# A change to a kernel

A Trainium2 kernel in raw Bass. Each change is traced through the code before it is run; then its result is given, and at the end why.

## The inputs

From the reference program:

~~~python
D_MODEL = 1024
BATCH = 1
SEQ = 1024
DEPTH = 1
N_META = 16
BLOCK = 128
SB_HEADS = 8
SB_HEAD_DIM = 64
SB_WIDTH = SB_HEADS * SB_HEAD_DIM
HG_HEADS = 4
HG_EXPAND = 128
HG_HEAD_DIM = 128
HG_F_WIDTH = HG_HEADS * HG_EXPAND
HG_WIDTH = HG_HEADS * HG_HEAD_DIM
MIX_WIDTH = SB_WIDTH + HG_WIDTH
IN_WIDTH = 3 * SB_WIDTH + 2 * HG_F_WIDTH + 2 * HG_WIDTH
D_FF = -(-8 * D_MODEL // (3 * 256)) * 256
RMS_EPS = 1e-6
kernel_name = "hymba_stickbreak_hgrn2_hybrid"
_drawn_inputs = setup_inputs
def setup_inputs(seed: int = 0) -> dict:
    key = jax.random.key(seed)
    ks = jax.random.split(key, 16)
    f32 = jnp.float32
    nrm = lambda k, shape, s: jax.random.normal(k, shape, f32) * s
    return {
        "x": nrm(ks[0], (BATCH, SEQ, D_MODEL), 1.0),
        "meta_tokens": nrm(ks[1], (N_META, D_MODEL), 1.0),
        "norm1_g": 1.0 + nrm(ks[2], (DEPTH, D_MODEL), 0.02),
        "w_in": nrm(ks[3], (DEPTH, D_MODEL, IN_WIDTH), D_MODEL ** -0.5),
        "sb_norm_g": 1.0 + nrm(ks[4], (DEPTH, SB_WIDTH), 0.02),
        "hg_norm_g": 1.0 + nrm(ks[5], (DEPTH, HG_WIDTH), 0.02),
        "hg_lb_logits": nrm(ks[6], (DEPTH + 1, HG_F_WIDTH), 0.5),
        "w_out": nrm(ks[7], (DEPTH, MIX_WIDTH, D_MODEL), MIX_WIDTH ** -0.5),
        "norm2_g": 1.0 + nrm(ks[8], (DEPTH, D_MODEL), 0.02),
        "w_gate": nrm(ks[9], (DEPTH, D_MODEL, D_FF), D_MODEL ** -0.5),
        "w_up": nrm(ks[10], (DEPTH, D_MODEL, D_FF), D_MODEL ** -0.5),
        "w_down": nrm(ks[11], (DEPTH, D_FF, D_MODEL), D_FF ** -0.5),
        "final_norm_g": 1.0 + nrm(ks[12], (D_MODEL,), 0.02),
    }
def setup_inputs(seed=0):
    import zlib
    import numpy as np
    out = dict(_drawn_inputs(seed))
    spreads = {}
    factors = {'sb_norm_g': 4.888, 'hg_norm_g': 7.726, 'norm2_g': 4.975, 'final_norm_g': 2.889}
    for name, (base, spread) in spreads.items():
        noise = np.random.default_rng([zlib.crc32(name.encode()), seed]).standard_normal(out[name].shape)
        drawn = base * np.exp(spread * noise) if base else spread * noise
        out[name] = __import__('jax').numpy.asarray(drawn.astype(out[name].dtype))
    for name, factor in factors.items():
        out[name] = (out[name] * factor).astype(out[name].dtype)
    return out
~~~

## The kernel

This version passes the check below. Parts that the changes do not touch are left out, as marked.

~~~python
import concourse.bass as bass
from concourse import mybir
from contextlib import ExitStack
F32 = mybir.dt.float32
F32R = mybir.dt.float32r
BF16 = mybir.dt.bfloat16
I32 = mybir.dt.int32
ALU = mybir.AluOpType
ACT = mybir.ActivationFunctionType
P = 128
D = 1024
SEQ = 1024
META = 16
L = SEQ + META
KT = D // P
TT = SEQ // P
# ... lines 17 to 28 left out
HALF = 512
UNIT = 4
LEVELS = [1, 2, 4, 8, 16, 32, 64]
class Signal:
    def __init__(self, sem, credit=0):
        self.sem, self.credit = sem, credit
    def done(self, n):
        return n + self.credit
# ... lines 37 to 40 left out
PIECES = []
# ... lines 42 to 45 left out
OFFSETS = {1: L - 272, 2: 512}
def place_of(n):
    _, b, lo, hi, _, _ = PIECES[n]
    off = OFFSETS.get(b, 0)
    return slice(off + lo, off + hi)
# ... lines 51 to 55 left out
PER_PAIR = len(PIECES) // 4
def key_tiles(lo, hi):
    tiles = [(META + P * j, j) for j in range(TT) if lo <= META + P * j < hi]
    return tiles + ([(0, TT)] if lo == 0 else [])
# ... lines 60 to 62 left out
HEAD_USES = ["a0", "a1", "a2", "b0", "b1", "b2", "bt0", "bt1", "bm", "q0", "q1", "g0", "g1"]
# ... lines 64 to 66 left out
THIRDS = [slice(0, 352), slice(352, 704), slice(704, L)]
FIRST_USES = ["a0", "b0", "a1", "b1", "a2", "b2"] + HEAD_USES[6:]
USES = [(j, u) for j in range(8) for u in (FIRST_USES if j == 0 else HEAD_USES if j < 4 else
                                 PAIR_USES if j == 4 else NEXT_USES if j == 5 else LATE_USES)]
USE = {ju: n for n, ju in enumerate(USES)}
# ... lines 72 to 87 left out
for _pair, _fill in enumerate((FIRST_FILL, LATER_FILL, LATER_FILL)):
    for _m, _parts in _fill.items():
        FILL.setdefault(_pair * PER_PAIR + _m, []).extend((5 + _pair, _part) for _part in _parts)
# ... lines 91 to 111 left out
def hybrid_layer(nc, x, meta, norm1_g, w_in, sb_g, hg_g, lb_logits, w_out, norm2_g,
# ... lines 113 to 121 left out
    with ctx:
        def sb(name, shape, dt=F32, stack=ctx):
            return stack.enter_context(nc.sbuf_tensor(name, shape, dt))
# ... lines 125 to 153 left out
        with ExitStack() as heads:
            mixed = sb("mixed", [P, KT, SEQ], stack=heads)
            bq = sb("bq", [P, 2, SEQ], stack=heads)
# ... lines 157 to 180 left out
            with ExitStack() as at:
                beta = sb("beta", [P, 2, 2, L], stack=at)
                probs = sb("probs", [P, 2, 2, L], stack=at)
                probs_t = sb("probs_t", [P, 2, HALF], stack=at)
# ... lines 185 to 240 left out
        def bank(n, w=HALF, rows=P):
            return ps[0:rows, n * HALF:n * HALF + w]
# ... lines 243 to 246 left out
        KEY_HALVES = [slice(0, P // 2), slice(P // 2, P)]
# ... lines 248 to 273 left out
        p_done, p_evac = signal("p_done"), signal("p_evac")
# ... lines 275 to 293 left out
        pt_first, pt_second = signal("pt_first"), signal("pt_second")
# ... lines 295 to 325 left out
        class Norm:
            def __init__(self, name, src, dst, square, a_hi, a_lo):
                self.a_hi, self.a_lo = a_hi, a_lo
                self.src, self.dst, self.square = src, dst, square
                self.summed, self.rooted = signal(name + "_summed"), signal(name + "_rooted")
                self.inverted, self.normed = signal(name + "_inverted"), signal(name + "_normed", 2)
                self.turned = signal(name + "_turned", 2)
                self.hi, self.lo = signal(name + "_hi"), signal(name + "_lo", 4)
            def cols(self, t, rows):
                return META_COLS if rows == META else bass.ts(t, P)
            def stats(self, act, t, s, rows=P):
                act.wait_ge(self.normed.sem, self.normed.free(t + 1))
                nc.scalar.activation(self.square[0:rows, s], self.src(t, s, rows), ACT.Square,
                                     accum_out=ssq[0:rows, s:s + 1]).then_inc(self.summed.sem, 1)
                act.wait_ge(self.summed.sem, self.summed.done(t + 1))
                nc.scalar.activation(std[0:rows, s:s + 1], ssq[0:rows, s:s + 1], ACT.Sqrt,
                                     scale=1.0 / D, bias=eps[0:rows]).then_inc(self.rooted.sem, 1)
            def high(self, act, t, s, rows=P):
                act.wait_ge(self.turned.sem, self.turned.done(t + 1))
                for b in range(2):
                    src = bank(2 * s + b).rearrange("p (k t) -> p k t", k=4)[:, :, 0:rows]
                    nc.scalar.activation(self.a_hi[:, 4 * b:4 * b + 4, self.cols(t, rows)], src, ACT.Copy)\
                        .then_inc(self.hi.sem, 1)
            def scale(self, dve, t, s, rows=P):
                dve.wait_ge(self.rooted.sem, self.rooted.done(t + 1))
                nc.vector.reciprocal(rstd[0:rows, s:s + 1], std[0:rows, s:s + 1]).then_inc(self.inverted.sem, 1)
                dve.wait_ge(self.inverted.sem, self.inverted.done(t + 1))
                dve.wait_ge(self.turned.sem, self.turned.free(t + 1))
                nc.vector.scalar_tensor_tensor(self.dst[0:rows, s], self.src(t, s, rows), rstd[0:rows, s:s + 1],
                                               gain[0:rows], ALU.mult, ALU.mult).then_inc(self.normed.sem, 1)
            def low(self, dve, t, s, rows=P):
                for b in range(2):
                    dve.wait_ge(self.hi.sem, self.hi.done(2 * t + b + 1))
                    src = bank(2 * s + b).rearrange("p (k t) -> p k t", k=4)[:, :, 0:rows]
                    c = self.cols(t, rows)
# ... lines 361 to 363 left out
            def transposes(self, pe, t, s, rows=P):
                pe.wait_ge(self.normed.sem, self.normed.done(t + 1))
                pe.wait_ge(self.lo.sem, self.lo.free(2 * t + 2))
                for k in range(KT):
                    last = nc.tensor.transpose(bank(2 * s + k // 4)[:, (k % 4) * P:(k % 4) * P + rows],
                                               self.dst[0:rows, s, k * P:(k + 1) * P], ident[0:rows, 0:rows])
                last.then_inc(self.turned.sem, 1)
        def rows_of(t):
            return P if t < TT else META
        n1 = Norm("n1", lambda t, s, rows: x_in[:, t, :] if t < TT else x_meta[:], x_norm, x_sq, act_hi, act_lo)
        def load_chunk(sp, name):
# ... lines 375 to 378 left out
            dst = w_raw[:].rearrange("p (k n) -> p k n", k=KT)
# ... lines 380 to 382 left out
            elif kind == "B" and j >= 4:
                parts = [(dst, w_in_v[:, :, SBQ + (j - 4) * P:SBQ + (j - 2) * P])]
            else:
                two = {"A": (HGF, HGI), "B": (HGQ, HGG)}[kind] if j < 4 else (SBK, SBV)
                parts = [(dst[:, :, b * P:(b + 1) * P], w_in_v[:, :, c + j % 4 * P:c + (j % 4 + 1) * P])
# ... lines 388 to 391 left out
        def copy_part(name, c):
            return nc.scalar.activation(slots[slot_of(name)][0][:, c], w_raw[:, c], ACT.Copy)
# ... lines 394 to 412 left out
        def bank_of(n):
            return (5, 7)[n % 2] if USES[n][0] < 5 else 7
        def project(pe, j, u, piece=None):
# ... lines 416 to 421 left out
            if not piece:
                back = 2 if USES[n][0] < 5 else 1
                if n >= back:
                    pe.wait_ge(p_evac.sem, p_evac.done(n - back + 1))
                    if j == 5 and u == "a0":
                        pe.wait_ge(p_evac.sem, p_evac.done(n))
# ... lines 428 to 441 left out
            elif kind == "bt":
                pe.wait_ge(p_evac.sem, p_evac.done(USE[j, "b2"] + 1))
# ... lines 444 to 450 left out
        def evacuate(act, j, u):
# ... lines 452 to 460 left out
            elif kind == "a":
                own = min(cols.stop, SEQ) - cols.start
                last = nc.scalar.activation(bf[:, par, META + cols.start:META + cols.start + own],
                                            bank(b, own), ACT.Copy)
                if own < w:
                    last = nc.scalar.activation(bf[:, par, 0:META], bank(b, w)[:, own:], ACT.Copy)
            elif kind in ("b", "bt"):
                last = nc.scalar.activation(bv[:, par, cols], bank(b, w), ACT.Copy)
            elif kind == "bm":
                last = nc.scalar.activation(bv_meta[0:META, par], bank(b, P, META), ACT.Copy)
            elif kind == "q":
                last = nc.scalar.activation(bq[:, par, cols], bank(b), ACT.Copy)
# ... lines 473 to 478 left out
            last.then_inc(p_evac.sem, 1)
        def right(ap, h):
            return ap.rearrange("p (b two j) -> p b two j", two=2, j=h)[:, :, 1, :]
        def unit_scores(pe, n):
# ... lines 483 to 495 left out
            for c in range(UNIT):
                cc = slice(half * HALF + c * P, half * HALF + (c + 1) * P)
                for rows in KEY_HALVES:
                    nc.tensor.matmul(bank(0)[rows, c * P:(c + 1) * P],
                                     bk[:, par, cc.start + rows.start:cc.start + rows.stop], bq[:, par, cc],
                                     start=True, stop=True)
            for l, h in enumerate(LEVELS):
                for c in range(UNIT):
# ... lines 504 to 506 left out
                    for rows in KEY_HALVES:
                        last = nc.tensor.matmul(bank(1 + l // 2)[rows, a:a + P // 2], keys[:, rows],
# ... lines 509 to 527 left out
        def unit_sums(pe, n):
            pe.wait_ge(h_square.sem, h_square.done(n + 1))
            for c in range(UNIT):
                for rows in QUARTERS:
                    last = nc.tensor.matmul(bank(4)[rows, 2 * P + c:2 * P + c + 1],
                                            (kd_nat, scores)[n % 2][:, c * P + rows.start:c * P + rows.stop],
# ... lines 534 to 590 left out
        def recurrence_scalar(act):
            def keys(n):
# ... lines 593 to 597 left out
                nc.scalar.activation(kd_nat[:], bank(6), ACT.Copy).then_inc(k_nat.sem, 1)
            def outputs(n):
# ... lines 600 to 603 left out
                nc.scalar.activation(mixed[:, MIX_HG + head, X_PARTS[half]], bank(0), ACT.Copy)\
# ... lines 605 to 611 left out
            for h in range(-1, HG_HEADS):
# ... lines 613 to 633 left out
                if j < HG_HEADS:
                    act.wait_ge(meta_turned.sem, meta_turned.done(j + 1))
                    nc.scalar.activation(meta_rows[:], bank(6, P, META), ACT.Copy).then_inc(meta_nat.sem, 1)
# ... lines 637 to 646 left out
        def tree_steps(dve, n):
            head, half = UNITS[n]
            cols = X_PARTS[half]
            q, f, k = bq[:, head % 2, cols], bf[:, head % 2, cols], bk[:, head % 2, cols]
# ... lines 651 to 684 left out
        def recurrence_vector(dve):
            def place(n):
# ... lines 687 to 705 left out
                for m, h in enumerate(LEVELS):
                    dst = right(scores[:], h)
                    src = masked[:, m * 2 * P:(m + 1) * 2 * P].rearrange("p (a j) -> p a j", j=h)
                    dve.wait_ge(placed.sem, placed.done(12 * n + 5 + m))
                    nc.vector.tensor_tensor(dst, dst, src, ALU.add).then_inc(placed.sem, 1)
# ... lines 711 to 720 left out
                                                   bank(6)[:, c * P:(c + 1) * P], ALU.mult, ALU.add)\
                        .then_inc(advanced.sem, 1)
                dve.wait_ge(advanced.sem, advanced.done(4 * n + 4))
            def invert(n):
                dve.wait_ge(h_root.sem, h_root.done(n + 1))
                c = slice(4 * (n % 2), 4 * (n % 2) + 4)
                nc.vector.reciprocal(inv[:, c], root[:, c]).then_inc(h_inv.sem, 1)
            def widen(n):
                dve.wait_ge(h_inv.sem, h_inv.done(n + 1))
                dve.wait_ge(h_sum.sem, h_sum.done(n + 1))
                dve.wait_ge(grown.sem, grown.done(n + 1 + (1 - n % 2)))
                c = slice(4 * (n % 2), 4 * (n % 2) + 4)
                nc.vector.tensor_copy((kd_nat, scores)[n % 2][:].rearrange("p (c t) -> p c t", c=UNIT),
                                      inv[:, c].unsqueeze(2).to_broadcast([P, UNIT, P])).then_inc(h_wide.sem, 1)
            def finish(n):
                head, half = UNITS[n]
                m = mixed[:, MIX_HG + head, X_PARTS[half]]
                dve.wait_ge(h_spread.sem, h_spread.done(n + 1))
                nc.vector.scalar_tensor_tensor(m, m, hgg[:, head:head + 1], bank(1 + n % 2), ALU.mult, ALU.mult)\
                    .then_inc(h_scaled.sem, 1)
                dve.wait_ge(h_scaled.sem, h_scaled.done(n + 1))
                nc.vector.tensor_tensor(m, m, gate_buf[head % 2][:, X_PARTS[half]], ALU.mult)\
                    .then_inc(h_mixed.sem, 1)
            def prepare(j):
                par = j % 2
                dve.wait_ge(p_evac.sem, p_evac.done(USE[j, "a2"] + 1))
                nc.vector.tensor_scalar(bf[:, par], bf[:, par], one_minus[:, j:j + 1], lower[:, j:j + 1],
                                        ALU.mult, ALU.add)
                nc.vector.tensor_scalar(bk[:, par], bk[:, par], one_minus[:, j:j + 1], None, ALU.mult)\
                    .then_inc(gates.sem, 1)
                dve.wait_ge(gates.sem, gates.done(j + 1))
                if j:
                    dve.wait_ge(meta_turned.sem, meta_turned.done(j))
                nc.vector.memset(meta_decay[:, META - 1:META], 1.0)
                nc.vector.tensor_tensor_scan(meta_decay[:, 0:META - 1][:, ::-1], bf[:, par, SEQ + 1:L][:, ::-1],
                                             ones[:, 0:META - 1], 1.0, ALU.mult, ALU.mult).then_inc(meta_k.sem, 1)
                dve.wait_ge(meta_k.sem, meta_k.done(2 * j + 1))
                nc.vector.tensor_tensor(meta_decay[:, META:], bk[:, par, SEQ:L], meta_decay[:, 0:META],
                                        ALU.mult).then_inc(meta_k.sem, 1)
                dve.wait_ge(p_evac.sem, p_evac.done(USE[j, "q1"] + 1))
                tree_steps(dve, 2 * j)
            dve.wait_ge(fills.sem, 1)
            for h in range(-1, HG_HEADS):
                j = h + 1
                if h >= 0:
                    low_chunk(dve, ("B", j))
                    place(2 * h)
                    tree_steps(dve, 2 * h + 1)
                    invert(2 * h)
                low_chunk(dve, ("A", j + 1))
                if h >= 0:
                    place(2 * h + 1)
                    widen(2 * h)
                if j < HG_HEADS:
                    prepare(j)
                    dve.wait_ge(meta_grown.sem, meta_grown.done(j + 1))
                    if j:
                        dve.wait_ge(o_done.sem, o_done.done(2 * j))
                    nc.vector.tensor_copy(state[:, 0], bank(6, P)).then_inc(started.sem, 1)
                if h >= 0:
                    invert(2 * h + 1)
                    widen(2 * h + 1)
                    finish(2 * h)
                for half in range(2):
                    if j < HG_HEADS:
                        n = USE[j, f"g{half}"]
                        g = gate_buf[j % 2][:, X_PARTS[half]]
                        dve.wait_ge(p_evac.sem, p_evac.done(n + 1))
                        nc.vector.tensor_tensor(g, g, bank(bank_of(n)), ALU.mult).then_inc(g_silu.sem, 1)
                if h >= 0:
                    if h == HG_HEADS - 1:
                        dve.wait_ge(g_silu.sem, g_silu.done(2 * HG_HEADS))
                    finish(2 * h + 1)
        NP = len(PIECES)
        SCALAR_COPIES = range(3 * PER_PAIR, NP - 2)
        def filling(n):
            for j, part in FILL.get(n, []):
                u, _, piece = part.partition(".")
                yield j, u, int(piece) if piece else None
        def tiles_of(n):
# ... lines 801 to 810 stand in the diff
                kv, w = pair % 2, hi - lo
                if b == 0:
                    pe.wait_ge(p_evac.sem, p_evac.done(USE[4 + pair, "q0" if pair else "q1"] + 1))
                if b == 4 and hi == width and pair:
                    pe.wait_ge(p_evac.sem, p_evac.done(USE[4 + pair, "q1"] + 1))
                if n >= 2:
                    pe.wait_ge(sig_done.sem, 2 * (n - 1))
                if n - 4 in SUMS_AT:
                    pe.wait_ge(s_root.sem, SUMS_AT[n - 4] + 1)
                if n - 2 in SUMS_AT:
                    head_norm_tensor(pe, SUMS_AT[n - 2], "sums", bank(n % 2)[:, HALF - 8:HALF])
                for q in QUARTERS:
                    for par in range(2):
                        rows = slice(64 * par, 64 * par + 64)
                        last = nc.tensor.matmul(bank(2 * par + n % 2, w)[q],
                                                bq[rows, kv, b * P + q.start:b * P + q.stop],
                                                bf[rows, kv, lo:hi], start=True, stop=hi < width)
                if hi == width:
                    for par in range(2):
                        last = nc.tensor.matmul(bank(2 * par + n % 2, w)[:, w - P:w], ident_bf[:], hidden_bf[:],
                                                start=False, stop=True)
# ... lines 832 to 844 stand in the diff
            def values(n):
                pair, b, lo, hi, width, _ = PIECES[n]
                tiles = tiles_of(n)
                pe.wait_ge(pt_first.sem, n + 1)
                pe.wait_ge(pt_second.sem, n + 1)
                e = 2 * pair + b // 4
                if hi == width and b % 4 == 0 and pair:
                    pe.wait_ge(p_evac.sem, p_evac.done(USE[4 + pair, "bt1" if b else "bm"] + 1))
                if hi == width and b % 4 == 0 and e:
                    pe.wait_ge(av_evac.sem, av_evac.done(e))
                for i, (_, t) in enumerate(tiles):
                    for par in range(2):
# ... lines 857 to 863 stand in the diff
            project(pe, HG_HEADS + 1, "q0")
            pe.wait_ge(h_mixed.sem, h_mixed.done(2 * HG_HEADS))
            score(0)
            score(1)
            for n in range(NP):
                if n + 2 < NP:
                    score(n + 2)
                if n in SPREAD_AT:
# ... lines 872 to 880 stand in the diff
                    project(pe, *f)
            values(NP - 1)
        def head_norm_tensor(pe, e, step, psum):
            if step == "sums":
                pe.wait_ge(s_square.sem, s_square.done(e + 1))
                for c in range(UNIT):
                    for rows in QUARTERS:
                        last = nc.tensor.matmul(psum[rows, 2 * c:2 * c + 2],
                                                squares[:, c * P + rows.start:c * P + rows.stop],
                                                ones_pair[:], start=True, stop=True)
                last.then_inc(s_sum.sem, 1)
            else:
                pe.wait_ge(s_wide.sem, s_wide.done(e + 1))
                for c in range(UNIT):
                    last = nc.tensor.transpose(psum[:, c * P:(c + 1) * P], spread[:, c * P:(c + 1) * P], ident[:])
                last.then_inc(s_spread.sem, 1)
        def kept_of(e):
            return kept[:, 8 * (e - 5):8 * (e - 5) + 8]
        WIDE = {5: spread, 6: squares, 7: probs_t[:, 0]}
        SPREAD_BANK = {5: 4, 6: 6, 7: 7}
        def last_norms_scalar(act):
            act.wait_ge(s_sum.sem, s_sum.done(8))
            nc.scalar.activation(kept_of(7), bank(7, 8), ACT.Sqrt, scale=1.0 / SB_DIM, bias=eps).then_inc(s_root.sem, 1)
            nc.scalar.activation(kept[:, 0:16], kept[:, 0:16], ACT.Sqrt, scale=1.0 / SB_DIM, bias=eps)\
                .then_inc(s_root.sem, 1)
        def last_norms_widen(dve):
            dve.wait_ge(s_root.sem, s_root.done(9))
            nc.vector.reciprocal(kept, kept).then_inc(s_inv.sem, 1)
            dve.wait_ge(s_inv.sem, s_inv.done(6))
            for e in LAST_HALVES:
                nc.vector.tensor_copy(WIDE[e].rearrange("p (c t) -> p c t", c=2 * UNIT),
                                      kept_of(e).unsqueeze(2).to_broadcast([P, 2 * UNIT, SB_DIM]))\
                    .then_inc(s_wide.sem, 1)
        def last_norms_tensor(pe):
            for n, e in enumerate(LAST_HALVES):
                pe.wait_ge(s_wide.sem, s_wide.done(5 + n + 1))
                for c in range(UNIT):
                    last = nc.tensor.transpose(bank(SPREAD_BANK[e])[:, c * P:(c + 1) * P],
                                               WIDE[e][:, c * P:(c + 1) * P], ident[:])
                last.then_inc(s_spread.sem, 1)
        def last_norms_finish(dve):
            dve.wait_ge(av_evac.sem, av_evac.done(8))
            for n, e in enumerate(LAST_HALVES):
                m = mixed[:, e // 2, X_PARTS[e % 2]]
                dve.wait_ge(s_spread.sem, s_spread.done(5 + n + 1))
                nc.vector.scalar_tensor_tensor(m, m, sbg[:, e // 2:e // 2 + 1], bank(SPREAD_BANK[e]),
                                               ALU.mult, ALU.mult).then_inc(s_mixed.sem, 1)
        def head_norm_scalar(act, e, psum):
            act.wait_ge(s_sum.sem, s_sum.done(e + 1))
            if e >= 5:
                nc.scalar.activation(kept_of(e), psum, ACT.Copy).then_inc(s_root.sem, 1)
                return
            if e:
                act.wait_ge(s_inv.sem, s_inv.done(e))
            nc.scalar.activation(root[:, 8:16], psum, ACT.Sqrt, scale=1.0 / SB_DIM, bias=eps)\
                .then_inc(s_root.sem, 1)
        def head_norm_widen(dve, e):
            dve.wait_ge(s_root.sem, s_root.done(e + 1))
            if e:
                dve.wait_ge(s_spread.sem, s_spread.done(e))
            nc.vector.reciprocal(inv[:, 8:16], root[:, 8:16]).then_inc(s_inv.sem, 1)
            dve.wait_ge(s_inv.sem, s_inv.done(e + 1))
            nc.vector.tensor_copy(spread.rearrange("p (c t) -> p c t", c=2 * UNIT),
                                  inv[:, 8:16].unsqueeze(2).to_broadcast([P, 2 * UNIT, SB_DIM]))\
                .then_inc(s_wide.sem, 1)
        def head_norm_finish(dve, e, psum):
            m = mixed[:, e // 2, X_PARTS[e % 2]]
            dve.wait_ge(s_spread.sem, s_spread.done(e + 1))
            dve.wait_ge(av_evac.sem, av_evac.done(e + 1))
            nc.vector.scalar_tensor_tensor(m, m, sbg[:, e // 2:e // 2 + 1], psum, ALU.mult, ALU.mult)\
                .then_inc(s_mixed.sem, 1)
        SPLITS = [(4 + t, half) for t in range(4) for half in range(2)] + \
            [(0, 0), (0, 1), (1, 0), (1, 1), (2, 0), (3, 0), (2, 1), (3, 1)]
        SPLIT_AT = {3 * PER_PAIR + 3 + i: SPLITS[2 * i:min(2 * i + 2, 13)] for i in range(7)}
        def split_scalar(act, t, half):
            if t < 4:
                e = 2 * t + half
                act.wait_ge(s_mixed.sem, s_mixed.done(e + 1 if e < 5 else 6 + LAST_HALVES.index(e)))
            act.wait_ge(p_done.sem, p_done.done(len(USES)))
            nc.scalar.activation(tok_hi[:, t, X_PARTS[half]], mixed[:, t, X_PARTS[half]], ACT.Copy)\
                .then_inc(m_hi.sem, 1)
        def split_vector(dve, t, half):
            dve.wait_ge(m_hi.sem, m_hi.done(SPLITS.index((t, half)) + 1))
            nc.vector.tensor_tensor(tok_lo[:, t, X_PARTS[half]], mixed[:, t, X_PARTS[half]],
                                    tok_hi[:, t, X_PARTS[half]].bitcast(F32), ALU.subtract).then_inc(m_lo.sem, 1)
        CHUNK_AT = {10: ("A", 6), PER_PAIR: ("B", 6), PER_PAIR + 13: ("A", 7), 2 * PER_PAIR + 13: ("O", 0)}
        def attention_scalar(act):
            def sigmoids(n):
                pair, b, lo, hi, width, buf = PIECES[n]
                w, cols = hi - lo, place_of(n)
                act.wait_ge(z_done.sem, z_done.done(n + 1))
                if last_user(n) is not None:
                    act.wait_ge(t_done.sem, t_done.done(2 * last_user(n) + 2))
                for par in range(2):
                    nc.scalar.activation(beta[:, par, buf, cols], bank(2 * par + n % 2, w), ACT.Sigmoid,
                                         scale=-SB_SCALE).then_inc(beta_done.sem, 1)
                for par in range(2):
                    nc.scalar.activation(probs[:, par, buf, cols], bank(2 * par + n % 2, w), ACT.Sigmoid,
                                         scale=SB_SCALE).then_inc(sig_done.sem, 1)
            def out_evac(e):
                act.wait_ge(av_done.sem, av_done.done(e + 1))
                if e:
                    act.wait_ge(s_sum.sem, s_sum.done(e))
                nc.scalar.activation(squares, bank(5), ACT.Square).then_inc(s_square.sem, 1)
                nc.scalar.activation(mixed[:, e // 2, X_PARTS[e % 2]], bank(5), ACT.Copy).then_inc(av_evac.sem, 1)
            def evacuate_filled(n):
                for j, u, piece in filling(n):
                    if piece != 0:
                        evacuate(act, j, u)
            evacuate(act, HG_HEADS + 1, "q0")
            act.wait_ge(h_mixed.sem, h_mixed.done(2 * HG_HEADS))
            sigmoids(0)
            sigmoids(1)
            for n in range(NP):
                if n + 2 < NP:
# ... lines 996 to 1004 stand in the diff
                if n - 1 in HALF_ENDS:
                    out_evac(HALF_ENDS.index(n - 1))
                for part in range(2):
                    if n - part in CHUNK_AT:
                        high_chunk(act, CHUNK_AT[n - part], None, part)
                for t, half in SPLIT_AT.get(n, []):
                    split_scalar(act, t, half)
            out_evac(7)
        def attention_vector(dve):
            def weigh(n):
                pair, b, lo, hi, width, buf = PIECES[n]
                a, z = place_of(n).start, place_of(n).stop
                for par in range(2):
                    c = beta[:, par, buf, a:z][:, ::-1]
                    dve.wait_ge(beta_done.sem, beta_done.done(2 * n + par + 1))
                    if hi == width:
                        begin = 1.0
                    else:
                        dve.wait_ge(scanned.sem, scanned.done(2 * (n - 1) + par + 1))
                        begin = beta[:, par, buf, z:z + 1]
                    nc.vector.tensor_tensor_scan(c, c, ones[:, 0:1].to_broadcast([P, hi - lo]),
                                                 begin, ALU.mult, ALU.mult).then_inc(scanned.sem, 1)
                end = z if hi < width else z - 1
                for par in range(2):
                    dve.wait_ge(scanned.sem, scanned.done(2 * n + par + 1))
                    dve.wait_ge(sig_done.sem, sig_done.done(2 * n + par + 1))
                    p_ = probs[:, par, buf, a:end]
                    nc.vector.tensor_tensor(p_, p_, beta[:, par, buf, a + 1:end + 1], ALU.mult)\
                        .then_inc(w_done.sem, 1)
            dve.wait_ge(h_mixed.sem, h_mixed.done(2 * HG_HEADS))
            weigh(0)
            weigh(1)
            for n in range(NP):
                w = len(tiles_of(n))
                if n in SPREAD_AT:
# ... lines 1040 to 1046 stand in the diff
                    weigh(n + 2)
                for part in range(2):
                    if n - 1 - part in CHUNK_AT:
                        low_chunk(dve, CHUNK_AT[n - 1 - part], part)
                for t, half in SPLIT_AT.get(n, []):
                    split_vector(dve, t, half)
        with nc.Block() as blk:
            @blk.sync
            def _(sp):
                for t in range(TT):
                    sp.dma_start(x_in[:, t], x2[t * P:(t + 1) * P, :]).then_inc(x_came[t].sem, 16)
                    if t == 3:
                        load_chunk(sp, ("A", 0))
                sp.dma_start(x_meta[:], meta).then_inc(x_came[TT].sem, 16)
                for name, _, _ in CHUNKS[1:]:
                    load_chunk(sp, name)
                load_chunk(sp, ("O", 2))
                load_chunk(sp, ("O", 3))
                def load_raw(n):
                    src = w_gate_v if n % 2 == 0 else w_up_v
                    sp.dma_start(raw[n % 2].rearrange("p (k n) -> p k n", k=KT),
                                 src[:, :, bass.ts(n // 2, CW)]).then_inc(raw_came[n % 2].sem, 16)
                def spill_h(t):
                    sp.wait_ge(o_add.sem, o_add.done(ADD_NO[t, 1] + 1))
                    sp.dma_start(h_spill[t * P:(t + 1) * P, :], h_res[:, t, :]).then_inc(x_came[t].sem, 16)
                def store_f(n):
                    j = n // 2
                    for i in (0, 3, 2, 1):
                        row, half = 2 * j + i // 2, i % 2
                        sp.wait_ge(weighed[i].sem, weighed[i].done(n + 1))
                        sp.dma_start(f_spill[row * P:(row + 1) * P, X_PARTS[half]], gated_unit(j, i))\
                            .then_inc(f_stored[4 * (j % 2) + i].sem, 16)
                def load_down(q):
                    half, f = q // FF_TILES, q % FF_TILES
                    if q >= 3:
                        sp.wait_ge(fd_lo.sem, fd_lo.done(q - 2))
                    sp.wait_ge(f_stored[4 * (f // 2 % 2) + 2 * (f % 2) + half].sem, 16 * (f // 4 + 1))
                    sp.dma_start(f_raw[q % 3], f_spill[f * P:(f + 1) * P, X_PARTS[half]])\
                        .then_inc(fd_came[q % 3].sem, 16)
                    if q >= 4:
                        sp.wait_ge(wd_lo.sem, wd_lo.done(q - 3))
                    sp.dma_start(down_raw[q % 4], w_down[0][f * P:(f + 1) * P, :]).then_inc(wd_came[q % 4].sem, 16)
                sp.wait_ge(w_low.sem, w_low.done(CHUNK_NO["O", 3] + 1))
                load_raw(0)
                for t in range(2):
                    spill_h(t)
                sp.wait_ge(n2_normed.sem, n2_normed.done(2))
                sp.wait_ge(x_came[0].sem, 32)
                sp.wait_ge(x_came[1].sem, 32)
                load_raw(1)
                for t in range(2, TT):
                    spill_h(t)
                for n in range(2, CHUNKS_GU):
                    sp.wait_ge(block_lo.sem, block_lo.done(LAST[n - 2] + 1))
                    load_raw(n)
                    if n % 2:
                        store_f(n - 2)
                sp.wait_ge(block_lo.sem, block_lo.done(LAST[CHUNKS_GU - 2] + 1))
                load_down(0)
                for w in weighed:
                    sp.wait_ge(w.sem, w.done(CHUNKS_GU - 1))
                load_down(1)
                sp.wait_ge(block_lo.sem, block_lo.done(len(PRODUCTS)))
                load_down(2)
                load_down(3)
                store_f(CHUNKS_GU - 1)
                def store_out(t):
                    sp.wait_ge(e_norm.sem, e_norm.done(t + 1))
                    sp.dma_start(out2[t * P:(t + 1) * P, :], out_stage[t % 2]).then_inc(stored[t % 2].sem, 16)
                for q in range(4, 2 * FF_TILES):
                    if q == FF_TILES + TAIL:
                        for t in range(4):
                            store_out(t)
                    load_down(q)
                for t in range(4, TT):
                    store_out(t)
                for st in stored:
                    sp.wait_ge(st.sem, 16 * TT // 2)
            @blk.gpsimd
            def _(pool):
# ... lines 1127 to 1131 left out
                with nc.allow_non_contiguous_dma(reason="a gain for each partition"):
                    for dst, src in ((sbg, sb_g[0]), (hgg, hg_g[0]), (logit0, lb_logits[0]), (logit1, lb_logits[1])):
                        pool.dma_start(dst, src.rearrange("(t p) -> p t", p=P)).then_inc(consts.sem, 16)
# ... lines 1135 to 1155 left out
                pool.wait_ge(n1.turned.sem, n1.turned.done(TT + 1))
# ... lines 1157 to 1173 left out
            def _(act):
# ... lines 1175 to 1206 left out
                high_chunk(act, ("O", 2), (t_done, 2 * NP))
                act.wait_ge(m_lo.sem, 16)
                high_chunk(act, ("O", 3), (t_done, 2 * NP))
                def block_high(m):
# ... lines 1211 to 1228 left out
                    nc.scalar.activation(ring(m)[0].rearrange("p (k n) -> p k n", k=UNIT), src, ACT.Copy)\
                        .then_inc(block_hi.sem, 1)
                def hold_p1(n):
# ... lines 1232 to 1234 left out
                    nc.scalar.activation(held[n % 2][0], bank(SETS[n % 2][0]), ACT.Copy).then_inc(p1_held.sem, 1)
                def hold_p5(n):
# ... lines 1237 to 1239 left out
                    nc.scalar.activation(held[n % 2][2], bank(SETS[n % 2][2]), ACT.Copy).then_inc(p5_held.sem, 1)
                def hold_u2(n):
# ... lines 1242 to 1244 left out
                    nc.scalar.activation(held[n % 2][1], bank(SETS[n % 2][0]), ACT.Copy).then_inc(u2_held.sem, 1)
# ... lines 1246 to 1269 left out
                def high(t):
# ... lines 1271 to 1273 left out
                    for b, k in enumerate((K0, K1)):
                        if b or t < UNIT:
                            nc.scalar.activation(tok_hi[:, k, t * P:(t + 1) * P],
                                                 bank(2 * (t % 2) + b).rearrange("p (k n) -> p k n", k=UNIT),
                                                 ACT.Copy).then_inc(y_high.sem, 1)
                        nc.scalar.activation(turned_rows(t)[:, X_PARTS[b]], bank(2 * (t % 2) + b), ACT.Copy)\
                            .then_inc(y_kept.sem, 1)
                def high_t1(t):
                    act.wait_ge(t1_ready.sem, t1_ready.done(t + 1))
                    late = slice(HALF + t * P, HALF + (t + 1) * P)
                    nc.scalar.activation(tok_hi[:, K0, late], Y11[:, t].rearrange("p (k n) -> p k n", k=UNIT),
                                         ACT.Copy).then_inc(t1_high.sem, 1)
                def high_t(src, hi_, ready, done, t):
                    act.wait_ge(ready.sem, ready.done(t + 1))
                    nc.scalar.activation(hi_[:, :, t * P:(t + 1) * P], src[:, t].rearrange("p (k n) -> p k n", k=UNIT),
                                         ACT.Copy).then_inc(done.sem, 1)
# ... lines 1290 to 1360 left out
                def f_high(q):
# ... lines 1362 to 1366 left out
                    nc.scalar.activation(ring(len(PRODUCTS) + q)[0], f_raw[q % 3], ACT.Copy).then_inc(fd_hi.sem, 1)
                def down_high(q):
# ... lines 1369 to 1375 left out
                    nc.scalar.activation(tok_hi[:, q % 8, :], down_raw[q % 4], ACT.Copy).then_inc(wd_hi.sem, 1)
# ... lines 1377 to 1721 left out
            def _(pe):
                pe.sem_inc(n1.turned.sem, 2)
                pe.wait_ge(filled.sem, 2)
                for step in (0, 1, 2, 3, "a0", 4, 5, "b0", 6, 7, "a1", 8, "b1", "a2", "b2"):
                    if isinstance(step, int):
                        n1.transposes(pe, step, step % 2, rows_of(step))
                    else:
                        tiles = min(TT + 1, -(-THIRDS[int(step[1])].stop // P))
                        pe.wait_ge(n1.lo.sem, n1.lo.done(2 * tiles))
# ... lines 1731 to 1759 left out
                pe.wait_ge(pt_first.sem, NP)
                pe.wait_ge(pt_second.sem, NP)
# ... lines 1762 to 1915 left out
~~~

## The check

Each version is built for the chip and then run in the instruction-level simulator with its race detector on. The run must end, and the outputs must be finite and agree with the reference within bounds. A version can fail by a data race, a semaphore race, a deadlock, NaN or inf, wrong values, a read of memory that it has not written, or a refusal by the build. The simulator fills memory that was never written with NaN and refuses most reads of bytes that still belong to an earlier tile. The race detector takes semaphore waits and drains, with what follows from them, as order. Queue order serves between TensorE's matmuls and transposes, except in the row-tile case below; on another engine it does not order a compute instruction's write after an earlier compute instruction's read, whatever the distance. It also counts as data races, when nothing orders them, two engines on one PSUM bank and 32-partition quadrant, reads included; two matmuls from different row tiles of one tiling mode into one bank and quadrant; and two Pool instructions in which different Q7 cores both read or both write the same 16 partitions, the cores being counted from each operand's start partition. A wait on an engine's compute instruction covers its earlier compute instructions. Most reads of SBUF or PSUM bytes last written under another tensor's name are refused, padding included.

## Change 1, to the kernel above

~~~diff
--- before.py
+++ after.py
@@ -801,10 +801,19 @@
             return key_tiles(PIECES[n][2], PIECES[n][3])
         FILLED_BY = {n: USE[last[-1][0], last[-1][1].partition(".")[0]]
                      for n in SPREAD_AT for last in [[f for m in range(n) for f in FILL.get(m, [])]] if last}
-        def turned(q, tiles=UNIT):
-            return bank(4 + 2 * q, tiles * P).rearrange("p (i h q) -> p i h q", h=2, q=P // 2)
-        def turned_to(q, tiles):
-            return probs_t[:, :, 0:tiles * P].rearrange("p h (i q) -> p i h q", q=P)[:, :, :, KEY_HALVES[q]]
+        ROTATED = 3 * PER_PAIR + 4
+        EARLY = range(ROTATED + 1, NP - 2)
+        TURNED_BANKS = [4, 6, 7]
+        def turned_bank(n, q):
+            return TURNED_BANKS[(2 * (n - ROTATED) + q) % 3] if n >= ROTATED else 4 + 2 * q
+        def turned(n, q, tiles=UNIT):
+            return bank(turned_bank(n, q), tiles * P).rearrange("p (i h q) -> p i h q", h=2, q=P // 2)
+        def keys_of(n):
+            if n > ROTATED and (n - ROTATED) % 2:
+                return bq[:, 0].rearrange("p (h q) -> p h q", h=2)
+            return probs_t[:]
+        def turned_to(n, q, tiles):
+            return keys_of(n)[:, :, 0:tiles * P].rearrange("p h (i q) -> p i h q", q=P)[:, :, :, KEY_HALVES[q]]
         def attention_tensor(pe):
             def score(n):
                 pair, b, lo, hi, width, buf = PIECES[n]
@@ -832,13 +841,15 @@
                 last.then_inc(z_done.sem, 1)
             def turn(n):
                 buf, off = PIECES[n][5], OFFSETS.get(PIECES[n][1], 0)
+                if n == ROTATED:
+                    pe.wait_ge(p_evac.sem, p_evac.done(len(USES)))
                 if n:
                     pe.wait_ge(pt_first.sem, n)
-                    pe.wait_ge(pt_second.sem, n)
+                    pe.wait_ge(pt_second.sem, n - 1 if n in EARLY else n)
                 for par in range(2):
                     pe.wait_ge(w_done.sem, 2 * n + par + 1)
                     for i, (col, _) in enumerate(tiles_of(n)):
-                        last = [nc.tensor.transpose(turned(q)[:, i, par], probs[rows, par, buf, off + col:off + col + P],
+                        last = [nc.tensor.transpose(turned(n, q)[:, i, par], probs[rows, par, buf, off + col:off + col + P],
                                                     ident[rows, rows]) for q, rows in enumerate(KEY_HALVES)]
                 for ins in last:
                     ins.then_inc(t_done.sem, 1)
@@ -857,7 +868,7 @@
                         v = bv_meta[:, pair % 2, par * SB_DIM:(par + 1) * SB_DIM] if t == TT else \
                             bv[:, pair % 2, t * P + par * SB_DIM:t * P + (par + 1) * SB_DIM]
                         dst = ps[64 * par:64 * par + 64, 5 * HALF + (b % 4) * P:5 * HALF + (b % 4 + 1) * P]
-                        last = nc.tensor.matmul(dst, v, probs_t[:, par, i * P:(i + 1) * P],
+                        last = nc.tensor.matmul(dst, v, keys_of(n)[:, par, i * P:(i + 1) * P],
                                                 start=hi == width and i == 0, stop=lo == 0 and i == len(tiles) - 1)
                 if lo == 0 and b % 4 == 3:
                     last.then_inc(av_done.sem, 1)
@@ -872,9 +883,12 @@
                     if n in FILLED_BY:
                         pe.wait_ge(p_evac.sem, p_evac.done(FILLED_BY[n] + 1))
                     head_norm_tensor(pe, SPREAD_AT[n], "spread", bank(7))
+                if n in EARLY:
+                    turn(n)
                 if n:
                     values(n - 1)
-                turn(n)
+                if n not in EARLY:
+                    turn(n)
                 for f in filling(n):
                     if n in SPREAD_AT:
                         pe.wait_ge(s_mixed.sem, SPREAD_AT[n] + 1)
@@ -996,9 +1010,9 @@
                     sigmoids(n + 2)
                 w = len(tiles_of(n))
                 act.wait_ge(t_done.sem, t_done.done(2 * n + 2))
-                nc.scalar.activation(turned_to(0, w), turned(0, w), ACT.Copy).then_inc(pt_first.sem, 1)
+                nc.scalar.activation(turned_to(n, 0, w), turned(n, 0, w), ACT.Copy).then_inc(pt_first.sem, 1)
                 if n in SCALAR_COPIES:
-                    nc.scalar.activation(turned_to(1, w), turned(1, w), ACT.Copy).then_inc(pt_second.sem, 1)
+                    nc.scalar.activation(turned_to(n, 1, w), turned(n, 1, w), ACT.Copy).then_inc(pt_second.sem, 1)
                 if n in SUMS_AT:
                     head_norm_scalar(act, SUMS_AT[n], bank(n % 2)[:, HALF - 8:HALF])
                 evacuate_filled(n)
@@ -1040,7 +1054,7 @@
                     head_norm_finish(dve, SPREAD_AT[n], bank(7))
                 if n not in SCALAR_COPIES:
                     dve.wait_ge(t_done.sem, t_done.done(2 * n + 2))
-                    nc.vector.tensor_copy(turned_to(1, w), turned(1, w)).then_inc(pt_second.sem, 1)
+                    nc.vector.tensor_copy(turned_to(n, 1, w), turned(n, 1, w)).then_inc(pt_second.sem, 1)
                 if SUMS_AT.get(n - 1, 5) < 5:
                     head_norm_widen(dve, SUMS_AT[n - 1])
                 if n + 2 < NP:
~~~

### Trace

1. The diff, hunk by hunk.
 - Helpers: `ROTATED = 3*PER_PAIR+4` (R below), `EARLY = range(R+1, NP-2)`, rotation of PSUM banks 4, 6, 7, and `keys_of`, which gives `bq[:, 0]` for odd n-R above R and `probs_t` otherwise.
 - `turn`: a wait on `p_evac` at R, a weaker `pt_second` wait in EARLY, and new transpose destinations.
 - `values`: the moving operand becomes `keys_of(n)`.
 - Tensor loop: in EARLY, `turn(n)` comes before `values(n-1)`.
 - Scalar and vector copies: new source and destination views.

2. Banks by hand, from `TURNED_BANKS[(2*(n-R)+q) % 3]`. n=R gives q0=4, q1=6, as below R. R+1 gives 7 and 4; R+2 gives 6 and 7; R+3 gives 4 and 6, and the cycle repeats. The two halves of one turn never share a bank. That matters because their transposes read partitions 0-63 and 64-127, which are different row tiles.

3. Can turn(n) overwrite a bank still being copied? The q1 bank of n is the q0 bank of n-1, and the wait `pe.wait_ge(pt_first.sem, n)` means first copies 0..n-1 are finished. The q0 bank of n is the q1 bank of n-2, and `pt_second >= n-1` means second copies 0..n-2 are finished.
 At R+1: bank 4 needs first copy R, which pt_first >= R+1 gives. Bank 7 held no earlier turn.
 At R+2: bank 6 needs second copy R, which pt_second >= R+1 gives. Bank 7 needs first copy R+1, which pt_first >= R+2 gives.
 The copy that may still run during turn(n) is second copy n-1, in the one bank that turn(n) does not write: bank 6 at R+1, bank 4 at R+2. No bank is shared by two engines.

4. Do different row tiles meet in one bank? Row tile 64-127 of turn(n) writes the bank that row tile 0-63 of turn(n-1) wrote. The Trainium skill says software must order row tiles on a bank. Here the path is turn(n-1), its two `t_done` increments, ACT's wait for `2*n` on them, its first copy, `pt_first` and PE's wait. That is semaphore order. The q0 bank has the same path through `pt_second`.

5. Bank 7 had other users. `bank_of` sends projections with j >= 5 there, and `head_norm_tensor(..., "spread", bank(7))` writes it. Projections: turn(R) now waits `p_evac.done(len(USES))`, so every evacuation is finished before R+1. Spread: DVE reads bank 7 in `head_norm_finish`. Only e < 5 goes through it at SPREAD_AT, since 5 to 7 have SPREAD_BANK after the loop. e=4 is the first half of pair 2. A DVE instruction issued before weigh(R+1) is covered by the PE wait `w_done >= 2*n+par+1`. The table of SPREAD_AT is left out, but a spread for e=4 in the last pair would not fit `LAST_HALVES` taking over from e=5.

6. Can the new `p_evac` wait hang? It would if a filled projection came in PE trip R or later, since `filling(n)` follows `turn(n)`. The fill lists are left out. `FILL` keys start at `_pair*PER_PAIR + _m` with `_pair` up to 2, so trip R would need `_m` = PER_PAIR+4. `split_scalar` in ACT trip 3*PER_PAIR+3 = R-1 already waits `p_done.done(len(USES))`. A projection in R+1 or later would already have hung, because turn(R+1) needs ACT's trip R. Only a fill exactly at R stays unexcluded. The printed lines show none, and ACT would have to stall in trip R-1 for one. A small residual risk remains.

7. Who uses `bq[:, 0]` in the last pair? `kv = pair % 2` makes pair 3 read `bq[rows, 1]`. Pair 2 read `bq[rows, 0]`, its last score being issued two trips before 3*PER_PAIR. The first new write to `bq[:, 0]` is the copy of R+1, after `t_done(2*(R+1)+2)`, hence after all earlier PE work. The old evacuation writes are covered by the p_evac wait at R, and through it by t_done. `bq` sits in `heads`, outside the `at` stack, so it is alive and the name does not change.

8. Are the views right? `bq[:, 0]` is [128, 1024]; with h=2 it becomes [128, 2, 512], the shape of `probs_t`. Both take the default float32, so neither the copies nor the matmul change dtype. A piece has at most four tiles, 512 columns, so every slice stays inside. Both key halves of every tile that `values` reads are written, under the name `bq`.

9. Is a keys buffer overwritten before `values` reads it? Copy n reuses the buffer of n-2. In EARLY, PE issues values(n-2) in trip n-1 and turn(n) in trip n, so the copy's wait on `t_done` covers values(n-2); the skill has matmuls completing in program order. R+2 writes `probs_t` after values(R), which PE issued in trip R+1. For NP-2 and NP-1 the old order returns and values(n-1) precedes turn(n). At R+1 the destination is `bq`, while values(R) may still read `probs_t`: separate bytes.

10. Semaphore values. `pt_second` comes from ACT up to NP-3 and from DVE for NP-2 and NP-1. Could DVE's increment stand in for ACT's? NP-2 is not in EARLY, so turn(NP-2) waits `pt_second >= NP-2`, all of ACT's. DVE's copy waits on that turn. The two engines' increments are therefore ordered, and `range(R+1, NP-2)` stops where it must. `values(n-1)` still waits pt_first and pt_second to n, so it reads no half-copied buffer. `t_done` still gains two per turn, and turn(n+1) cannot start before ACT consumed n.

11. Does the reorder close a cycle? turn(n) needs pt_first n (ACT trip n-1) and w_done (weigh in DVE trip n-2). ACT trip n waits turn(n), then `out_evac` waits values(n-1), which PE issues in the same trip. values(n-1) opening a half waits `av_evac` from ACT trip n-1, whose `av_done` came from PE trip n-1. No edge points forward.

12. After the loop: values(NP-1) waits both copy counts to NP, so PE may then use banks 4, 6 and 7. ACT's `out_evac(7)` waits av_done(8), after every read of `bq[:, 0]`, and only then come `high_chunk` O 2 and O 3. SP's `load_raw(0)` waits `w_low` for O 3. The widening into `probs_t[:, 0]` waits `s_root.done(9)`, behind the last sums. Memory placed over `bq` later is in lines left out; the printed paths into that phase pass `av_done`.

13. Weighing: no printed line gives a failure. The riskiest new access is turn(n) writing PSUM while second copy n-1 still reads. It is closed by the three-bank rotation with `pt_first >= n` and `pt_second >= n-1`. What stays open is the hidden fill table against the wait at R, and hidden views near `bq`. The forecast is a pass.

Verdict before the run: it passes the check (chance of passing: 83 in 100).

### Result

The version passed the check. It also gave the right result on a Trainium2 chip.

## Why change 1 passed

A near version failed with a semaphore race:

~~~text
SemaphoreRace: DVE (I-4339) increments semaphore 151:pt_second from 54 to 55 and is not ordered after PE (I-10929)'s wait for it >= 54, which can be met by Activation (I-1544) (incremented it to 54) and also by this update: on hardware the wait may pass after either.
~~~

From that version to this one:

~~~diff
--- before.py
+++ after.py
@@ -803,4 +803,5 @@
                      for n in SPREAD_AT for last in [[f for m in range(n) for f in FILL.get(m, [])]] if last}
         ROTATED = 3 * PER_PAIR + 4
+        EARLY = range(ROTATED + 1, NP - 2)
         TURNED_BANKS = [4, 6, 7]
         def turned_bank(n, q):
@@ -845,5 +846,5 @@
                 if n:
                     pe.wait_ge(pt_first.sem, n)
-                    pe.wait_ge(pt_second.sem, n - 1 if ROTATED < n < NP - 1 else n)
+                    pe.wait_ge(pt_second.sem, n - 1 if n in EARLY else n)
                 for par in range(2):
                     pe.wait_ge(w_done.sem, 2 * n + par + 1)
@@ -883,9 +884,9 @@
                         pe.wait_ge(p_evac.sem, p_evac.done(FILLED_BY[n] + 1))
                     head_norm_tensor(pe, SPREAD_AT[n], "spread", bank(7))
-                if n > ROTATED:
+                if n in EARLY:
                     turn(n)
                 if n:
                     values(n - 1)
-                if n <= ROTATED:
+                if n not in EARLY:
                     turn(n)
                 for f in filling(n):
~~~

The easiest place to break is the handover of `pt_second`. `SCALAR_COPIES = range(3 * PER_PAIR, NP - 2)` gives ACT the second copies up to NP-3, and DVE makes those of NP-2 and NP-1. The message's change of engine, Activation to 54 and DVE to 55, fits NP = 56.

In the near version `if n > ROTATED` also issued turn(54) before values(53), and its wait was `n - 1`, 53. DVE's copy 54 needs only `t_done` of turn(54). Its increment was therefore ordered neither after ACT's increment to 54 nor after PE's wait for 54 in values(53), which stood after that turn. Either engine's increment could meet that wait. The message names only a PE wait for 54; values(53) is the likely one, since turn(54) waits for 53 and turn(55) for 55.

`EARLY = range(ROTATED + 1, NP - 2)` ends the early turns at 53. At trip 54 `values(n - 1)` waits for 54 first, then turn(54) waits for 54, and only then can `t_done` release DVE. The rule: an increment that a wait did not count, but that could stand in for one it counted, must be ordered after the wait or after the increments that the wait counted.

The PSUM side holds by the rotation: turn(n) avoids the bank of second copy n-1, and `pt_first` and `pt_second` cover the two it writes.

The trace in hindsight. The forecast was right. Step 10 decided it, with step 9's "values(n-1) precedes turn(n)": it tested whether DVE's increment could replace ACT's and closed on the end of `EARLY`. It named the wait in turn(NP-2), not the one in values(NP-3) that the near version most likely exposed.

Step 7 is false in "two trips before 3*PER_PAIR": pair 2's last score is number 3*PER_PAIR-1, issued as `score(n + 2)` in trip 3*PER_PAIR-3, three trips before. The conclusion stands. Step 10's "comes from ACT up to NP-3" leaves out the second copies below 3*PER_PAIR, which DVE makes; that earlier handover is not touched by the reorder, which starts at R+1.

Steps 5, 6, 8 and 12 leaned on left-out tables or later views. The run settles step 6's doubt about a fill at R and shows no conflict in bank 7 or over `bq`.

To carry over. When a change moves one engine's work ahead of its own wait on a semaphore that two engines increment in turn, check at the handover that the second engine's increment is still ordered after every wait for the first engine's last count, or after the first engine's last increment.
